# Two-layer transformer trunk with gated mixing, three-branch attention, FFN and embeddings

A Trainium2 kernel in Tile, and a series of changes to it. Each change is traced through the code, then its result is given.

The kernel runs 256 tokens of width 2048 through gated mixing, attention, feed-forward and per-layer embedding steps. Most fp32 matmul operands are split by ScalarE and VectorE into a rounded float32r part and a remainder, and `mm3` sums three TensorE products of those parts in a PSUM bank. Weights stream from HBM in blocks, and `weave` runs a block and then the steps that `PLAN` names for that entry, so statistics, transposes and attention heads are issued between weight blocks. For each head, `scores` builds the weights of two full branches and one compressed branch in a tile `L`, `transposes` turns them around, and `values` of each odd head writes a pair of heads into `oT`. No semaphore is written by hand: the order follows from the reads and writes of tiles in the order of the code.

## The inputs

The reference program's inputs, by name, type and shape:

~~~text
x: float32 [1, 256, 2048]
p: float32 [2, 1, 256, 256]
norm_mix: float32 [2, 2048]
norm_ffn: float32 [2, 2048]
norm_ple: float32 [2, 2048]
a_w_in: float32 [1, 2048, 4096]
a_norm_v: float32 [1, 2048]
a_w_s: float32 [1, 16, 128, 128]
a_b_s: float32 [1, 16, 128]
a_w_out: float32 [1, 2048, 2048]
kv_norm: float32 [2048]
kv_w: float32 [2048, 1536]
k_norm: float32 [3, 128]
cmp_pe_k: float32 [32, 128]
cmp_pe_v: float32 [32, 128]
cmp_wk1: float32 [4096, 256]
cmp_wk2: float32 [256, 128]
cmp_wv1: float32 [4096, 256]
cmp_wv2: float32 [256, 128]
b_w_in: float32 [1, 2048, 2096]
b_q_norm: float32 [1, 128]
b_w_out: float32 [1, 2048, 2048]
rel_bias: float32 [32, 16]
ffn_w_in: float32 [2, 2048, 11264]
ffn_w_out: float32 [2, 5632, 2048]
ple_w: float32 [2, 256, 2048]
ple_gate: float32 [2, 2048, 2048]
~~~

## The kernel

This version passes the check below. Parts that the changes do not touch are left out, as marked.

~~~python
import math
from contextlib import ExitStack
import concourse.bass as bass
import concourse.tile as tile
from concourse import mybir
from concourse.masks import make_identity
from concourse._compat import with_exitstack
F32 = mybir.dt.float32
F32R = mybir.dt.float32r
AF = mybir.ActivationFunctionType
ALU = mybir.AluOpType
AX = mybir.AxisListType
D = 2048
SEQ = 256
TT = 2
P = 128
KD = D // P
FFN = 5632
KF = FFN // P
NC = 512
NCH = D // NC
FCH = FFN // NC
H = 16
HD = 128
G = 2
NB = 32
PLE = 256
EPS = 1e-6
NEG = -1e30
KT = 2
RW = 528
BC = 32
SCALE = HD ** -0.5
Q_CHUNKS = [(0, 3, 432, 48), (3, 4, 512, 0), (7, 3, 384, 0), (10, 3, 384, 0), (13, 3, 384, 0)]
PLAN = {
    "v1": " |  |  | x0 | x1 | sq0 sq1 | sq2 sq3 rs | v0",
    "ple": "e0 x0 | e1 x1 | pj | ",
    "kvc": "e2 | e3 | x2 | x3 |  |  |  | ",
    "kv0": "cT0 |  | kb0 | kb1 | cT1 kb2 | kb3 | kb4 | kb5",
    "kv1": "kb6 | kT0 kb7 | vb0 | kh vb1 | kk vb2 | vb3 | | vb4",
    "q0": "kt vb5 | kT1 | vb6 | vb7 |  | vh | vv | ",
    "q3": " |  |  | qT0 | s0 | s1 | t0 | s2",
    "q7": "t1 |  | v1 qT3 | t2 s3 |  | s4 | t3 | s5",
    "q10": "v3 t4 | s6 | t5 | qT7 | s7 | v5 t6 | s8 | t7",
    "q13": " | s9 | v7 t8 | qT10 | t9 s10 |  | s11 | v9 t10",
    "bo": "s12 | t11 |  | v11 t12 | qT13 | s13 | s14 | t13 | s15 | v13 t14 | t15 | v15",
}
PK_GAIN = 0
PK_KN = 7 * KD
PK_QN = PK_KN + 3
PK_PE = PK_QN + 1
PK_BS = PK_PE + 64
PK_ANY = PK_BS + 16
PK_W = PK_ANY + 1
G_MIX0, G_FFN0, G_PLE0, G_KV, G_MIX1, G_FFN1, G_PLE1 = range(7)
NPAIR = KD // 2
class Pairs:
    def __init__(self, seven, later):
        self.seven, self.later = seven, later
        self.num = [3 if j in seven else 5 if j in later else 2 for j in range(NPAIR)]
        self.off = [sum(self.num[:j]) for j in range(NPAIR)]
        assert sum(self.num) <= EX_N
    def of_unit(self, c):
        return self.seven + tuple(j for j in self.later if c >= self.later[j])
EX_N = 28
FFN_PAIRS = Pairs((2, 4, 6), {0: 2, 1: 3, 5: 1})
PLE_PAIRS = Pairs((), {3: 0, 5: 0, 7: 0})
@with_exitstack
def trunk_kernel(ctx: ExitStack, tc: tile.TileContext, a: dict, out: bass.AP):
    nc = tc.nc
    const = ctx.enter_context(tc.tile_pool(name="const", bufs=1))
    act_p = ctx.enter_context(tc.tile_pool(name="actp", bufs=1))
    tp = ctx.enter_context(tc.tile_pool(name="tp", bufs=2))
    sm = ctx.enter_context(tc.tile_pool(name="sm", bufs=2))
    ps_acc = ctx.enter_context(tc.tile_pool(name="ps_acc", bufs=4, space=bass.MemoryType.PSUM))
    gen = {}
    def open_gen(wide):
        if gen:
            gen["stack"].close()
        gen["stack"] = ctx.enter_context(ExitStack())
        gen["pool"] = gen["stack"].enter_context(
            tc.tile_pool(name="ps_two" if wide else "ps_gen", bufs=2 if wide else 4, space=bass.MemoryType.PSUM))
    open_gen(False)
    dram = ctx.enter_context(tc.tile_pool(name="dram", bufs=1, space=bass.MemoryType.DRAM))
    ident = const.tile([P, P], F32, name="ident")
    make_identity(nc, ident)
    pk = const.tile([P, PK_W + 8], F32, name="pk")
    for c0, c1 in ((0, KD), (KD, PK_W)):
        nc.scalar.dma_start(pk[:, c0:c1], a["pk"][:, c0:c1])
    neg_half = const.tile([P, 16], F32, name="neg_half")
    nc.vector.memset(neg_half, -0.5)
    xp = ctx.enter_context(tc.tile_pool(name="xp", bufs=1, reuse_waits="tile"))
    cur = {}
    def new_x():
        cur["x"] = xp.tile([P, TT, D], F32, tag="x", name="x_sb")
    new_x()
    nc.scalar.activation(neg_half[:, 8:], neg_half[:, :8], AF.Copy)
    def gain(which, k):
        c = PK_GAIN + which * KD + k
        return pk[:, c:c + 1]
    def f32v(t):
        return t.bitcast(F32)
    def split(hi, lo, src, scale=None):
        if scale is None:
            nc.scalar.activation(hi, src, AF.Copy)
            nc.vector.tensor_tensor(lo, src, f32v(hi), ALU.subtract)
        else:
            nc.scalar.activation(hi, src, AF.Copy, scale=scale)
            nc.vector.scalar_tensor_tensor(lo, src, scale, f32v(hi), op0=ALU.mult, op1=ALU.subtract)
    def mm3(ps, lh, ll, rh, rl, start, stop):
        nc.tensor.matmul(ps, lh, rh, start=start, stop=False)
        nc.tensor.matmul(ps, lh, rl, start=False, stop=False)
        nc.tensor.matmul(ps, ll, rh, start=False, stop=stop)
    def open_stream(wide):
        cur["sb"] = es = ExitStack()
        cur["kt"] = 2 * KT if wide else KT
        cur["nblk"] = cur["nw"] = 0
        cur["four"] = cur["want_four"] = False
        for nm in ("raw", "wh", "wl"):
            cur[nm] = es.enter_context(tc.tile_pool(name="w_" + nm, bufs=2 if wide else 4, reuse_waits="tile"))
        cur["third"] = es.enter_context(tc.tile_pool(name="w_third", bufs=1, reuse_waits="tile")) if wide else None
        return es
    def wtile(nm, dt, i):
        pool = cur["third"] if cur["third"] is not None and i % 3 == 0 else cur[nm]
        return pool.tile([P, cur["kt"] * NC], dt, tag=nm, name=nm)
    def acc_bank(nm):
        return ps_acc.tile([P, NC], F32, tag="acc", name=nm)
    def gen_bank(nm):
        return gen["pool"].tile([P, NC], F32, tag="gen", name=nm)
    def two_banks(nm):
        return gen["pool"].tile([P, 2 * NC], F32, tag="two", name=nm)
    def rsqrt_mean(dst, ss, n):
        w = ss.shape[-1]
        ms = sm.tile([P, 16], F32, tag="ms", name="ms")
        pr = ss.shape[0]
        nc.vector.tensor_scalar(ms[:pr, :w], ss, 1.0 / n, EPS, op0=ALU.mult, op1=ALU.add)
        nc.gpsimd.tensor_tensor(dst, ms[:pr, :w], neg_half[:pr, :w], ALU.pow)
    last_load = [None]
# ... lines 139 to 152 left out
    def wpair():
        n = 4 if cur["four"] else 3
        if cur["nw"] % n == 0:
            cur["four"], cur["nw"] = cur["want_four"], 0
        i = cur["nw"]
        cur["nw"] += 1
        if cur["four"]:
            if i % 4 == 0:
                w4 = xp.tile([P, 2, D], F32R, tag="x", name="w4")
                return w4[:, 0, :], w4[:, 1, :]
            i = i % 4 - 1
        return wtile("wh", F32R, i), wtile("wl", F32R, i)
    def wblock(src, off, n, kt=KT, parts=1, gains=None):
        raw = wraw(src, off, kt, n, parts)
        wh, wl = wpair()
        if gains is not None:
            for j in range(kt):
                f = slice(j * n, (j + 1) * n)
                split(wh[:, f], wl[:, f], raw[:, f], gain(gains[0], gains[1] + j))
            return wh, wl
        for i in range(parts):
            f = slice(i * kt * n // parts, (i + 1) * kt * n // parts)
            split(wh[:, f], wl[:, f], raw[:, f])
        return wh, wl
    def gemm_acc(nm):
        return [acc_bank(f"{nm}_{t}") for t in range(TT)]
    def gemm_blocks(accs, acth, actl, src, off, n, nk, parts=1, which=None, extra=None):
        def block(kb, kt):
            pieces = parts if kb == 0 else 1
            wh, wl = wblock(src, off + kb * P * n, n, kt, pieces, None if which is None else (which, kb))
            order = [(t, j) for t in range(TT) for j in range(kt)]
            for t, j in order if pieces == 1 else sorted(order, key=lambda tj: tj[1]):
                cs = slice(t * P, (t + 1) * P)
                k = kb + j
                if extra and (k, t) in extra[2]:
                    form = [ex[:, extra[2][k, t], :] for ex in extra[:2]]
                else:
                    form = acth[:, k, cs], actl[:, k, cs]
                mm3(accs[t][:, :n], form[0], form[1],
                    wh[:, j * n:(j + 1) * n], wl[:, j * n:(j + 1) * n],
                    start=(k == 0), stop=(k == nk - 1))
        return [lambda kb=kb: block(kb, min(cur["kt"], nk - kb)) for kb in range(0, nk, cur["kt"])]
    todo = {}
    def weave(blocks, plan=None):
        plan = plan.split("|") if plan else [""] * len(blocks)
        assert len(plan) == len(blocks)
        for blk, names in zip(blocks, plan):
            blk()
            for nm in names.split():
                todo.pop(nm)()
    def gemm(nm, acth, actl, src, off, n, nk, plan=None, which=None):
        accs = gemm_acc(nm)
        weave(gemm_blocks(accs, acth, actl, src, off, n, nk, which=which), plan)
        return accs
    def big_pair(tag, nm):
        hi = act_p.tile([P, KD, SEQ], F32R, tag=tag + "h", name=nm + "h")
        lo = act_p.tile([P, KD, SEQ], F32R, tag=tag + "l", name=nm + "l")
        return hi, lo
    def x_chunk_stats(ss, c):
        for t in range(TT):
            junk = tp.tile([P, NC], F32, tag="t1", name="junk")
            nc.scalar.activation(junk, cur["x"][:, t, c * NC:(c + 1) * NC], AF.Square,
                                 accum_out=ss[:, t, c:c + 1])
# ... lines 216 to 228 left out
    def new_forms(pool, nm, tag):
        return big_pair(tag, nm) + (pool.tile([P, EX_N, P], F32R, tag="exh", name="exh", align_bytes=512),
                                    pool.tile([P, EX_N, P], F32R, tag="exl", name="exl", align_bytes=512))
    def x_chunk_forms(dst, which, c, pairs=FFN_PAIRS):
        hi, lo, exh, exl = dst
        for j in (2 * c, 2 * c + 1):
# ... lines 235 to 240 left out
            f = tp.tile([P, 8, P], F32, tag="t2", name="f")
            for i in range(2):
                nc.scalar.activation(f[:, 2 * i:2 * i + 2, :].rearrange("p t s -> p (t s)"),
                                     pt[:, i * SEQ:(i + 1) * SEQ], AF.Copy, scale=gain(which, k + i))
            e, ne = pairs.off[j], pairs.num[j]
            if j not in pairs.seven and j not in pairs.later:
                nc.vector.tensor_tensor(f[:, 4:6, :], f[:, 0:4:2, :], f[:, 1:4:2, :], ALU.subtract)
            else:
                if j in pairs.later:
                    ne = 4
                    nc.vector.tensor_tensor(f[:, 4:6, :], f[:, 0:4:2, :], f[:, 1:4:2, :], ALU.subtract)
                    split(exh[:, e + 4, :], exl[:, e + 4, :], f[:, 1, :])
                else:
                    nc.vector.tensor_tensor(f[:, 4, :], f[:, 0, :], f[:, 1, :], ALU.subtract)
                a0, a1, b0, b1 = (f[:, i, :] for i in range(4))
                s2, s4 = (f[:, 2 + ne + i, :] for i in range(2))
                nc.vector.scalar_tensor_tensor(a1, a1, -1.0, b1, op0=ALU.mult, op1=ALU.subtract)
                nc.vector.scalar_tensor_tensor(s2, a1, -1.0, a0, op0=ALU.mult, op1=ALU.subtract)
                nc.vector.tensor_tensor(s4, b0, s2, ALU.subtract)
            split(hi[:, k:k + 2, :].rearrange("p k s -> p (k s)"), lo[:, k:k + 2, :].rearrange("p k s -> p (k s)"),
                  f[:, 0:4, :].rearrange("p f s -> p (f s)"))
            split(exh[:, e:e + ne, :], exl[:, e:e + ne, :], f[:, 4:4 + ne, :])
    def new_ss():
        return sm.tile([P, TT, NCH], F32, tag="ss", name="ss")
    def finish_rstd(ss):
        tot = sm.tile([P, TT], F32, tag="tot", name="tot")
        nc.vector.tensor_reduce(tot, ss, axis=AX.X, op=ALU.add)
        r = sm.tile([P, TT], F32, tag="rstd", name="rstd")
        rsqrt_mean(r, tot, D)
        return r
    def add_to_x(accs, c):
        for t in range(TT):
            xs = cur["x"][:, t, c * NC:(c + 1) * NC]
            nc.vector.tensor_tensor(xs, accs[t], xs, ALU.add)
    def mid_T(dst, k0, src):
        hi, lo = dst
        for kk in range(0, 4, 2):
            pt = gen_bank("mT")
            for j in range(2):
                for t in range(TT):
                    nc.tensor.transpose(pt[:, j * SEQ + t * P:j * SEQ + (t + 1) * P],
                                        src[:, t, (kk + j) * P:(kk + j + 1) * P], ident)
            dsth = hi[:, k0 + kk:k0 + kk + 2, :].rearrange("p k s -> p (k s)")
            dstl = lo[:, k0 + kk:k0 + kk + 2, :].rearrange("p k s -> p (k s)")
            split(dsth, dstl, pt)
    xd = dram.tile([P, TT, D], F32, name="xd")
    def spill_x(c):
        cs = slice(c * NC, (c + 1) * NC)
        nc.gpsimd.dma_start(xd[:, :, cs], cur["x"][:, :, cs])
    CH_D = D * NC
    open_stream(False)
    hT = big_pair("h", "hA")
    def load_xT(kk, parts=1):
        xt = tp.tile([P, KT * SEQ], F32, tag="t0", name="xt")
        for i in range(parts):
            f = slice(i * KT * SEQ // parts, (i + 1) * KT * SEQ // parts)
            nc.sync.dma_start(xt[:, f], a["xT"][:, kk * SEQ:(kk + KT) * SEQ][:, f])
        for j in range(KT):
            split(hT[0][:, kk + j, :], hT[1][:, kk + j, :], xt[:, j * SEQ:(j + 1) * SEQ],
                  gain(G_MIX0, kk + j))
    def load_x(t):
        with tc.issue_after(last_load[0].ins):
            nc.sync.dma_start(cur["x"][:, t, :], a["x"][t * P:(t + 1) * P, :])
    bias_rep = dram.tile([BC, H, RW], F32, name="bias_rep")
    def load_bias():
        both = tp.tile([33, RW + H], F32, tag="t1", name="tbl")
        oh, tbl = both[:, :RW], both[:, RW:]
        nc.vector.memset(tbl, 1.0)
        with tc.issue_after(last_load[0].ins):
            nc.sync.dma_start(tbl[:NB, :], a["rel"])
            nc.sync.dma_start(oh, a["onehot"])
        return tbl, oh
    def prepare_bias(tbl, oh):
        rt = tp.tile([H, RW], F32, tag="t0", name="rt")
        for hs in (slice(0, RW // 2), slice(RW // 2, RW)):
            pr = gen_bank("pr")
            nc.tensor.matmul(pr[:H, :RW // 2], tbl, oh[:, hs], start=True, stop=True)
            nc.vector.tensor_copy(rt[:, hs], pr[:H, :RW // 2])
        d0 = dram.tile([H, RW], F32, name="d0")
        nc.sync.dma_start(d0, rt)
        d0v = d0[:, :]
        nc.sync.dma_start(bias_rep, bass.AP(tensor=d0v.tensor, offset=d0v.offset,
                                            ap=[[0, BC], [RW, H], [1, RW]]))
    with ExitStack() as actx:
        ap_ = actx.enter_context(tc.tile_pool(name="ap", bufs=1))
        v_sb = ap_.tile([P, TT, D], F32, name="v_sb")
        gv = ap_.tile([P, D], F32, name="gv")
# ... lines 328 to 330 left out
        def v_out(c, accs):
            for t in range(TT):
                vs = v_sb[:, t, c * NC:(c + 1) * NC]
                nc.scalar.activation(vs, accs[t], AF.Gelu_apprx_tanh, scale=rs[0][:, t:t + 1])
                junk = tp.tile([P, NC], F32, tag="t1", name="junk")
                nc.scalar.activation(junk, vs, AF.Square, accum_out=ssv[:, t, c:c + 1])
# ... lines 337 to 339 left out
        for b, blk in enumerate(blks):
            blk()
            if b + 1 < len(blks):
                load_xT((b + 1) * KT)
        todo["x0"], todo["x1"] = lambda: load_x(0), lambda: load_x(1)
        for cc in range(NCH):
            todo[f"sq{cc}"] = lambda cc=cc: x_chunk_stats(ss, cc)
        todo["rs"] = lambda: rs.append(finish_rstd(ss))
        todo["v0"] = lambda: v_out(0, accs0)
        accs = gemm("v1", hT[0], hT[1], a["a_w_in"], (NCH + 1) * CH_D, NC, KD, PLAN["v1"])
        v_out(1, accs)
        with tc.issue_after(last_load[0].ins):
# ... lines 352 to 359 left out
        for c in range(NCH):
            accs = gemm(f"u{c}", hT[0], hT[1], a["a_w_in"], c * CH_D, NC, KD)
            u = tp.tile([P, TT, NC], F32, tag="t0", name="u")
            for t in range(TT):
                nc.scalar.activation(u[:, t, :], accs[t], AF.Gelu_apprx_tanh, scale=rs[:, t:t + 1])
            ws = ap_.tile([P, 4, P], F32, tag="ws", name="ws", bufs=2)
# ... lines 366 to 369 left out
            wsh = ap_.tile([P, 4, P], F32R, tag="wsh", name="wsh", bufs=2)
            wsl = ap_.tile([P, 4, P], F32R, tag="wsl", name="wsl", bufs=2)
            split(wsh, wsl, ws)
            vh = tp.tile([P, TT, NC], F32R, tag="t1", name="vh")
            vl = tp.tile([P, TT, NC], F32R, tag="t2", name="vl")
            for t in range(TT):
                vs = v_sb[:, t, c * NC:(c + 1) * NC]
                nc.vector.scalar_tensor_tensor(vs, vs, rv[:, t:t + 1], gv[:, c * NC:(c + 1) * NC],
                                               op0=ALU.mult, op1=ALU.mult)
                split(vh[:, t, :], vl[:, t, :], vs)
            for gg in range(0, 4, 2):
# ... lines 381 to 395 left out
    exp = xctx.enter_context(tc.tile_pool(name="exp", bufs=1, side="right", reuse_waits="tile"))
# ... lines 397 to 411 left out
    def block_unit(c, forms, win, pairs, early=()):
# ... lines 413 to 418 left out
        def prod(b, j, form, wh, wl, s, stop):
            if b not in bank:
                bank[b] = (gen_bank if b in (1, 6, 7) else acc_bank)(f"p{b}")
            ws = slice(s * NC, (s + 1) * NC)
            mm3(bank[b], form[0], form[1], wh[:, ws], wl[:, ws], b not in done, stop)
            done.add(b)
        def plain(k, t):
            return hi[:, k, t * P:(t + 1) * P], lo[:, k, t * P:(t + 1) * P]
        def extra(e):
            return exh[:, e, :], exl[:, e, :]
        for at_, j in enumerate(order):
# ... lines 430 to 436 left out
            if j in pairs7:
                s3, s2, s4 = (extra(e + i) for i in ((0, 2, 3) if j in pairs.later else (0, 1, 2)))
                t13 = tp.tile([P, 2, NC], F32, tag="t2", name="t13")
                nc.vector.tensor_tensor(t13, r[:, 1:3], r[:, 0:1].to_broadcast([P, 2, NC]), ALU.subtract)
                t24 = tp.tile([P, 2, NC], F32, tag="t2", name="t24")
# ... lines 442 to 467 left out
    def add(o, p, i):
        nc.vector.tensor_tensor(o, p, i, ALU.add)
    def ffn_unit(c, forms, win, rstd, early=()):
        bank = block_unit(c, forms, win, FFN_PAIRS, early)
        rs = rstd[0]
        A = tp.tile([P, TT, NC], F32, tag="t0", name="gt")
        B = tp.tile([P, TT, NC], F32, tag="t1", name="up")
        nc.scalar.activation(A[:, 0], bank[1], AF.Copy)
        add(B[:, 0], bank[6], A[:, 0])
        add(B[:, 1], bank[7], B[:, 0])
# ... lines 478 to 480 left out
        nc.scalar.activation(A[:, 1], A[:, 1], AF.Silu, scale=rs[:, 1:2])
        nc.vector.tensor_tensor(B, bank[5].unsqueeze(1).to_broadcast([P, TT, NC]), B, ALU.add)
        nc.vector.scalar_tensor_tensor(B[:, 1], B[:, 1], rs[:, 1:2], A[:, 1], op0=ALU.mult, op1=ALU.mult)
        add(B[:, 0], bank[3], B[:, 0])
        nc.vector.scalar_tensor_tensor(B[:, 0], B[:, 0], rs[:, 0:1], A[:, 0], op0=ALU.mult, op1=ALU.mult)
        return B
    def ffn(layer, hT, ss, which, which_next):
# ... lines 488 to 497 left out
        def out_job(p, c, nT):
# ... lines 499 to 503 left out
            if nT is None:
                part = tp.tile([P, TT, NC], F32, tag="t0", name="part")
                for t in range(TT):
                    nc.scalar.activation(part[:, t, :], accs[t], AF.Copy)
                nc.gpsimd.dma_start(xd[:, :, cs], part, accum_op=ALU.add)
            else:
# ... lines 510 to 534 left out
    def ple(layer, hT, ss, done):
        rs = finish_rstd(ss)
        pt = tp.tile([P, 2, SEQ], F32, tag="t1", name="pt")
        with tc.issue_after(last_load[0].ins):
            nc.sync.dma_start(pt, a["pT"][layer])
        pth = tp.tile([P, 2, SEQ], F32R, tag="t1", name="pth")
        ptl = tp.tile([P, 2, SEQ], F32R, tag="t0", name="ptl")
# ... lines 542 to 544 left out
        def embed(c):
            pj = [gen_bank("pj") for _ in range(TT)]
            for blk in gemm_blocks(pj, pth, ptl, a["ple_w"][layer], c * PLE * NC, NC, 2):
                blk()
            return pj
        def sigmoid(sg, t, src):
            nc.scalar.activation(sg[:, t], src, AF.Sigmoid, scale=rs[:, t:t + 1])
        def add_embedded(c, t, pj, sg):
            for hs in (slice(0, NC // 2), slice(NC // 2, NC)):
                nc.vector.tensor_tensor(sg[:, t, hs], pj[t][:, hs], sg[:, t, hs], ALU.mult)
                xs = cur["x"][:, t, c * NC + hs.start:c * NC + hs.stop]
                nc.vector.tensor_tensor(xs, sg[:, t, hs], xs, ALU.add)
        def unit(u, early=()):
            bank = block_unit(u, hT, gate, pairs, early)
            pj = embed(2 * u), embed(2 * u + 1)
            A = tp.tile([P, TT, NC], F32, tag="t0", name="sgA")
            B = tp.tile([P, TT, NC], F32, tag="t1", name="sgB")
            nc.scalar.activation(A[:, 0], bank[1], AF.Copy)
            add(B[:, 0], bank[6], A[:, 0])
            add(B[:, 1], bank[7], B[:, 0])
# ... lines 565 to 567 left out
            sigmoid(A, 1, A[:, 1])
            nc.vector.tensor_tensor(B, bank[5].unsqueeze(1).to_broadcast([P, TT, NC]), B, ALU.add)
            sigmoid(B, 1, B[:, 1])
            add(B[:, 0], bank[3], B[:, 0])
            sigmoid(B, 0, B[:, 0])
            def out(i):
                for t in range(TT):
                    add_embedded(2 * u + i, t, pj[i], (B, A)[i])
            return [lambda: out(0), lambda: done(2 * u), lambda: out(1), lambda: done(2 * u + 1)]
        steps = unit(0)
        if layer == 0:
            todo["e2"], todo["x2"], todo["e3"], todo["x3"] = unit(1, steps)
            return
        todo["e0"], todo["x0"], todo["e1"], todo["x1"] = steps
        rows = {(2 * j, 1): pairs.off[j] + 4 for j in pairs.later}
        for c in range(2, NCH):
            accs = gemm_acc(f"pg{c}")
            blks = gemm_blocks(accs, hT[0], hT[1], gate, c * CH_D, NC, KD, extra=(hT[2], hT[3], rows))
            pjs = []
            todo["pj"] = lambda: pjs.extend(embed(c))
            weave(blks, PLAN["ple"] if c == 2 else "pj |  |  | ")
            sg = tp.tile([P, TT, NC], F32, tag="t0", name="sg")
            for t in range(TT):
# ... lines 591 to 597 left out
    def after_ple0(c):
        x_chunk_T(hT2, None, c)
        x_chunk_stats(ss2, c)
# ... lines 601 to 605 left out
    with ExitStack() as bctx:
        bp = bctx.enter_context(tc.tile_pool(name="bp", bufs=1))
        places = {"cmp": bctx.enter_context(ExitStack())}
        cmp_p = places["cmp"].enter_context(tc.tile_pool(name="cmpp", bufs=1))
        def att():
            if "at" not in places:
                places["cmp"].close()
                places["at"] = bctx.enter_context(tc.tile_pool(name="at", bufs=2))
            return places["at"]
        KTW = 2 * SEQ + 16
        KTh = bp.tile([P, G, KTW], F32R, name="KTh")
        KTl = bp.tile([P, G, KTW], F32R, name="KTl")
        Vh = bp.tile([P, 2, TT, G, HD], F32R, name="Vh")
        Vl = bp.tile([P, 2, TT, G, HD], F32R, name="Vl")
        VC = bp.tile([P, G, HD], F32R, name="VC")
        brv = bias_rep[:, :, :]
        sel = bp.tile([60, 30], F32, name="sel")
        nc.vector.tensor_tensor(sel, ident[:60, :30], ident[:60, 30:60], ALU.add)
        zeros = bp.tile([P, 68], F32, name="zeros")
        nc.vector.memset(zeros, 0.0)
        w2 = bp.tile([P, 2, 2, HD], F32, name="w2")
        nc.gpsimd.dma_start(w2, a["cmp_w2"])
        def compress_steps(kv):
            st = {}
            def part(b):
# ... lines 631 to 642 left out
                if b == 7:
                    st["hid"] = tp.tile([60, NC], F32, tag="t2", name="hid")
                    nc.vector.tensor_copy(st["hid"], ph[:60, :])
            def hidden():
# ... lines 647 to 651 left out
                if kv == 1:
                    rep = st["rep"] = tp.tile([P, 2, G, P], F32, tag="t2", name="rep")
                    nc.vector.memset(rep, 0.0)
                    for j in range(2):
                        nc.scalar.activation(rep[:, j].rearrange("p g (i m) -> p g i m", i=4)[:, :, :3, :15],
                                             pt[:, j * 32:j * 32 + 30].rearrange("p (g m) -> p g m", g=G).unsqueeze(2)
                                             .to_broadcast([P, G, 3, 15]), AF.Gelu_apprx_tanh)
                    return
                st["hidT"] = sm.tile([P, 2, 32], F32, tag="hidT", name="hidT_sb")
                nc.scalar.activation(st["hidT"][:, :, :30], pt[:, :64].rearrange("p (j m) -> p j m", j=2)[:, :, :30],
                                     AF.Gelu_apprx_tanh)
            def keys():
                po = gen_bank("cmpo")
                for j in range(2):
                    nc.tensor.matmul(po[:30, :HD], st["hidT"][:, j, :30], w2[:, 0, j, :], start=(j == 0), stop=(j == 1))
                kc = st["kc"] = tp.tile([30, HD], F32, tag="t2", name="kc")
                nc.vector.tensor_copy(kc, po[:30, :HD])
                junk = tp.tile([30, HD], F32, tag="t2", name="junk")
                ssc = sm.tile([30, 1], F32, tag="ssc", name="ssc")
                nc.scalar.activation(junk, kc, AF.Square, accum_out=ssc)
                rc = sm.tile([30, 1], F32, tag="rc", name="rc")
                rsqrt_mean(rc, ssc, HD)
                nc.vector.tensor_scalar(kc, kc, rc, None, op0=ALU.mult)
            def keys_T():
                pk2 = gen_bank("kcT")
                nc.tensor.transpose(pk2[:, :30], st["kc"], ident[:30, :30])
                kct = sm.tile([P, G, 16], F32, tag="kct", name="kct")
                nc.vector.memset(kct, 0.0)
                nc.vector.tensor_scalar(kct[:, :, :15], pk2[:, :30].rearrange("p (g j) -> p g j", g=G),
                                        pk[:, PK_KN:PK_KN + 1], None, op0=ALU.mult)
                split(KTh[:, :, :16], KTl[:, :, :16], kct)
            def values():
                po = gen_bank("cmpo")
                for g in range(G):
                    for j in range(2):
                        nc.tensor.matmul(po[:, g * HD:(g + 1) * HD], st["rep"][:, j, g, :],
                                         w2[:, 1, j, :], start=(j == 0), stop=(j == 1))
                pov = po[:, :G * HD].rearrange("p (g d) -> p g d", g=G)
                nc.scalar.activation(VC, pov, AF.Copy)
                nc.vector.tensor_tensor(VC[32:64], pov[32:64], f32v(VC[32:64]), ALU.subtract)
            return ([lambda b=b: part(b) for b in range(8)],
                    [hidden, keys, keys_T] if kv == 0 else [hidden, values])
        def kv_proc(br, accs):
            kr = tp.tile([P, TT, G, HD], F32, tag="t0", name="kr")
            for t in range(TT):
                r1 = rs[:, t:t + 1]
                nc.scalar.activation(kr[:, t].rearrange("p g d -> p (g d)"), accs[t][:, :256], AF.Copy, scale=r1)
                split(Vh[:, br, t].rearrange("p g d -> p (g d)"), Vl[:, br, t].rearrange("p g d -> p (g d)"),
                      accs[t][:, 256:], r1)
            sq = tp.tile([P, TT * G, HD], F32, tag="t2", name="sqk")
            krf = kr.rearrange("p t g d -> p (t g) d")
            nc.scalar.activation(sq, krf, AF.Square)
            ssk = sm.tile([P, 12], F32, tag="ssk", name="ssk")[:, :4]
            nc.vector.tensor_reduce(ssk, sq, axis=AX.X, op=ALU.add)
            rk = sm.tile([P, 4], F32, tag="rk", name="rk")
            rsqrt_mean(rk, ssk, HD)
            nc.vector.tensor_tensor(krf, krf, rk.unsqueeze(2).to_broadcast([P, 4, HD]), ALU.mult)
            def k_T():
                pt = gen_bank("ksT")
                for g in range(G):
                    for t in range(TT):
                        nc.tensor.transpose(pt[:, g * SEQ + t * P:g * SEQ + (t + 1) * P], kr[:, t, g, :], ident)
                for t in range(TT):
                    bs = slice(16 + t * 256 + br * P, 16 + t * 256 + (br + 1) * P)
                    split(KTh[:, :, bs], KTl[:, :, bs], pt.rearrange("p (g t s) -> p g t s", g=G, t=TT)[:, :, t],
                          pk[:, PK_KN + 1 + br:PK_KN + 2 + br])
            return k_T
        cmpT = [None, None]
        def cmp_proc(accs):
            kvc = tp.tile([P, TT, NC], F32, tag="t0", name="kvc")
            for t in range(TT):
                nc.scalar.activation(kvc[:, t, :], accs[t], AF.Copy, scale=rs[:, t:t + 1])
            def c_T(kv):
                pt = gen_bank("kvT")
                for g in range(G):
                    for t in range(TT):
                        nc.tensor.transpose(pt[:, g * SEQ + t * P:g * SEQ + (t + 1) * P],
                                            kvc[:, t, kv * 256 + g * HD:kv * 256 + (g + 1) * HD], ident)
                Tf = tp.tile([P, 32, 30], F32, tag="t2", name="Tf")
                for half in range(2):
                    pe = pk[:, PK_PE + kv * 32 + half * 16:PK_PE + kv * 32 + half * 16 + 16]
                    for g in range(G):
                        src = pt[:, g * SEQ:(g + 1) * SEQ].rearrange("p (j l) -> p l j", l=16)
                        nc.vector.tensor_tensor(Tf[:, half * 16:(half + 1) * 16, g * 15:(g + 1) * 15],
                                                src[:, :, half:half + 15],
                                                pe.unsqueeze(2).to_broadcast([P, 16, 15]), ALU.add)
                T = cmpT[kv] = cmp_p.tile([P, 32 * 60 + 68], F32R, tag=f"T{kv}", name="T", align_bytes=512)
                Tv = T[:, :32 * 60].rearrange("p (l m) -> p l m", m=60)
                split(Tv[:, :, :30], Tv[:, :, 30:], Tf)
                nc.vector.tensor_copy(T[:, 32 * 60:], zeros)
            return [lambda: c_T(0), lambda: c_T(1)]
        accs = gemm("kvc", hT2[0], hT2[1], a["kv_w"], 0, NC, KD, PLAN["kvc"], G_KV)
        rs = finish_rstd(ss2)
        todo["cT0"], todo["cT1"] = cmp_proc(accs)
        for kv, names in ((0, ("kh", "kk", "kt")), (1, ("vh", "vv"))):
            parts, steps = compress_steps(kv)
            for b in range(8):
                todo[f"{'kv'[kv]}b{b}"] = parts[b]
            todo.update(zip(names, steps))
        accs = gemm("kv0", hT2[0], hT2[1], a["kv_w"], CH_D, NC, KD, PLAN["kv0"], G_KV)
        todo["kT0"] = kv_proc(0, accs)
        accs = gemm("kv1", hT2[0], hT2[1], a["kv_w"], 2 * CH_D, NC, KD, PLAN["kv1"], G_KV)
        todo["kT1"] = kv_proc(1, accs)
        gates = bp.tile([P, H, 6], F32, name="gates")
        oT = []
        pair = {}
        def attn_steps(h, qh, ql, e):
            g = h // (H // G)
            st = {}
            def scores():
                S = two_banks("s")
                q1h, q1l = qh[:, e, P:], ql[:, e, P:]
                q0h, q0l = qh[:, e, :P], ql[:, e, :P]
                mm3(S[:, 224:512], q1h, q1l, KTh[:, g, :288], KTl[:, g, :288], True, True)
                mm3(S[:, 512:752], q1h, q1l, KTh[:, g, 288:], KTl[:, g, 288:], True, True)
                mm3(S[:, 752:], q0h, q0l, KTh[:, g, :272], KTl[:, g, :272], True, True)
                bias = att().tile([P, 416], F32, tag="bias", name="bias", align_bytes=128, bufs=3)
# ... lines 769 to 772 left out
                L = att().tile([P, 896], F32, tag="L", name="L", align_bytes=128)
                L1 = L[:, :512].rearrange("p (k b s) -> p k b s", k=2, b=2)
                LC = L[:, 864:896].rearrange("p (b s) -> p b s", b=2)
# ... lines 776 to 779 left out
                b0 = bias[:, P:SEQ]
                rows = [(4, LC[:, 0], S[:, 224:240], bias[:, 16:272].rearrange("p (i r) -> p i r", r=16)[:, :, 15]),
                        (0, L1[:, :, 0], s1v[:, :, 0], b1), (1, L1[:, :, 1], s1v[:, :, 1], b1),
                        (5, LC[:, 1], S[:, 752:768], bias[:, 144:400].rearrange("p (i r) -> p i r", r=16)[:, :, 15]),
                        (2, L0[:, 0], s0v[:, 0], b0), (3, L0[:, 1], s0v[:, 1], b0)]
                nmx = att().tile([P, 6], F32, tag="nmx", name="nmx")
                sums = att().tile([P, 6], F32, tag="sums", name="sums")
                for r, lv, sv_, bv in rows:
                    nc.vector.tensor_tensor_reduce(out=lv, in0=sv_, in1=bv, scale=-1.0, scalar=3e38,
                                                   op0=ALU.add, op1=ALU.min, accum_out=nmx[:, r:r + 1])
                    nc.scalar.activation(lv, lv, AF.Exp, bias=nmx[:, r:r + 1], scale=-1.0,
                                         accum_out=sums[:, r:r + 1])
                rr = att().tile([P, 6], F32, tag="rr", name="rr")
                nc.vector.reciprocal(rr, sums)
                nc.vector.tensor_tensor(rr, rr, gates[:, h, :], ALU.mult)
                lc = L[:, 864:896]
                nc.vector.tensor_tensor(LC, LC, rr[:, 4:6].unsqueeze(2).to_broadcast([P, 2, 16]), ALU.mult)
                nc.scalar.activation(L[:, 512:576].bitcast(F32R).rearrange("p (i m) -> p i m", i=2),
                                     lc.unsqueeze(1).to_broadcast([P, 2, 32]), AF.Copy)
                nc.vector.tensor_tensor(L1, L1, rr[:, 0:2].unsqueeze(1).unsqueeze(3).to_broadcast([P, 2, 2, P]),
                                        ALU.mult)
                nc.vector.tensor_tensor(L0, L0, rr[:, 2:4].unsqueeze(2).to_broadcast([P, 2, P]), ALU.mult)
                nc.vector.tensor_tensor(L[:, 576:608], lc, L[:, 512:544], ALU.subtract)
                st["L"] = L
            def transposes():
                L = st["L"]
                pab = two_banks("pab")
                pa, pb = pab[:, :NC], pab[:, NC:]
                for b in range(2):
                    nc.tensor.transpose(pa[:, b * SEQ:b * SEQ + P], L[:, 608 + b * P:608 + (b + 1) * P], ident)
                    nc.tensor.transpose(pa[:, b * SEQ + P:(b + 1) * SEQ], L[:, b * P:(b + 1) * P], ident)
                    nc.tensor.transpose(pb[:, b * P:(b + 1) * P], L[:, 256 + b * P:256 + (b + 1) * P], ident)
                    nc.tensor.transpose(pb[:, 384 - b * P:512 - b * P], L[:, 512 + b * 16:640 + b * 16], ident)
                par = h % 2
                if par == 0:
                    pair["bh"] = att().tile([P, 2, 4, P], F32R, tag="pbh", name="pbh", align_bytes=128, bufs=1)
                    pair["bl"] = att().tile([P, 2, 2, P], F32R, tag="pbl", name="pbl", align_bytes=128, bufs=1)
                    for nm in ("pah", "pal"):
                        pair[nm] = att().tile([P, 2, 2, SEQ], F32R, tag=nm, name=nm, align_bytes=128, bufs=1)
                split(*(pair[nm][:, par].rearrange("p b s -> p (b s)") for nm in ("pah", "pal")), pa)
                bh = pair["bh"][:, par].rearrange("p j s -> p (j s)")
                nc.scalar.activation(bh, pb, AF.Copy)
                nc.vector.tensor_tensor(pair["bl"][:, par].rearrange("p j s -> p (j s)"), pb[:, :SEQ],
                                        f32v(bh[:, :SEQ]), ALU.subtract)
            def values():
                if not oT:
# ... lines 826 to 840 left out
        def q_proc(accs, h0, nh, n, c0):
            q = tp.tile([P, TT, 4, HD], F32, tag="t0", name="q")
            for t in range(TT):
                nc.scalar.activation(q[:, t, :nh, :], accs[t][:, c0:n].rearrange("p (h d) -> p h d", d=HD),
                                     AF.Copy, scale=rs[:, t:t + 1])
            if c0:
                for t in range(TT):
                    gp = accs[t][:, :48].rearrange("p (h b) -> p h b", b=3)
                    o = 2 - 2 * t
                    nc.scalar.activation(gates[:, :, o:o + 2], gp[:, :, 1:3], AF.Sigmoid, scale=rs[:, t:t + 1])
                    nc.scalar.activation(gates[:, :, 5 - t:6 - t], gp[:, :, 0:1], AF.Sigmoid, scale=rs[:, t:t + 1])
                nc.vector.tensor_scalar(gates[:, :, 5], gates[:, :, 5], pk[:, PK_ANY:PK_ANY + 1], None, op0=ALU.mult)
            sq = tp.tile([P, TT, 4, HD], F32, tag="t0", name="sqq")
            nc.scalar.activation(sq[:, :, :nh, :], q[:, :, :nh, :], AF.Square)
            ssq = sm.tile([P, TT, 4], F32, tag="ssq", name="ssq")
            nc.vector.memset(ssq, 1.0)
            nc.vector.tensor_reduce(ssq[:, :, :nh], sq[:, :, :nh, :], axis=AX.X, op=ALU.add)
            rq = sm.tile([P, TT, 4], F32, tag="rq", name="rq")
            rsqrt_mean(rq.rearrange("p t h -> p (t h)"), ssq.rearrange("p t h -> p (t h)"), HD)
            for t in range(TT):
                nc.vector.scalar_tensor_tensor(q[:, t, :nh, :], q[:, t, :nh, :], SCALE,
                                               rq[:, t, :nh].unsqueeze(2).to_broadcast([P, nh, HD]),
                                               op0=ALU.mult, op1=ALU.mult)
            qh = tp.tile([P, 4, SEQ], F32R, tag="t1", name="qh")
            ql = tp.tile([P, 4, SEQ], F32R, tag="t2", name="ql")
            def q_T():
                pts = two_banks("qT")
                for e in range(nh):
                    for t in range(TT):
                        nc.tensor.transpose(pts[:, e * SEQ + t * P:e * SEQ + (t + 1) * P], q[:, t, e, :], ident)
                for e0 in range(0, nh, 2):
                    ne = min(2, nh - e0)
                    split(qh[:, e0:e0 + ne, :].rearrange("p e s -> p (e s)"),
                          ql[:, e0:e0 + ne, :].rearrange("p e s -> p (e s)"), pts[:, e0 * SEQ:(e0 + ne) * SEQ],
                          pk[:, PK_QN:PK_QN + 1])
            return q_T, [attn_steps(h0 + e, qh, ql, e) for e in range(nh)]
        off = 0
        for h0, nh, n, c0 in Q_CHUNKS:
            if h0 == 3:
                open_gen(True)
            accs = gemm(f"q{h0}", hT2[0], hT2[1], a["b_w_in"], off, n, KD, PLAN[f"q{h0}"], G_MIX1)
            off += D * n
            todo[f"qT{h0}"], heads = q_proc(accs, h0, nh, n, c0)
            for e, (scores, transposes, values) in enumerate(heads):
                todo.update({f"s{h0 + e}": scores, f"t{h0 + e}": transposes})
                if (h0 + e) % 2:
                    todo[f"v{h0 + e}"] = values
        acc2 = [gemm_acc(f"bo{c}") for c in range(2)]
        blk2 = [gemm_blocks(acc2[c], oT[0], oT[1], a["b_w_out"], c * CH_D, NC, KD) for c in range(2)]
        weave(blk2[0][:6] + blk2[1][:6], PLAN["bo"])
        open_gen(False)
    assert not todo
    xctx = ExitStack()
    exp = xctx.enter_context(tc.tile_pool(name="exp", bufs=1, side="right", reuse_waits="tile"))
    hT = new_forms(exp, "hF1", "big")
    ss = new_ss()
    for c in range(NCH):
        if c < 2:
            accs = acc2[c]
            blks = blk2[c][6:]
        else:
            accs = gemm_acc(f"bo{c}")
            blks = gemm_blocks(accs, oT[0], oT[1], a["b_w_out"], c * CH_D, NC, KD)
        weave(blks)
        add_to_x(accs, c)
        spill_x(c)
# ... lines 907 to 912 left out
    def store(c):
        for t in range(TT):
            nc.scalar.dma_start(out[t * P:(t + 1) * P, c * NC:(c + 1) * NC], cur["x"][:, t, c * NC:(c + 1) * NC])
# ... lines 916 to 918 left out
def _tiled(w, widths=None):
    import numpy as np
    K, N = w.shape
    widths = widths or [NC] * (N // NC)
    flat = np.empty(K * N, dtype=w.dtype)
    o = c0 = 0
    for n in widths:
        blk = flat[o:o + K * n].reshape(K // (P * KT), P, KT, n)
        blk[...] = w[:, c0:c0 + n].reshape(K // (P * KT), KT, P, n).transpose(0, 2, 1, 3)
        o += K * n
        c0 += n
    return flat
def _paired(w):
    import numpy as np
    K, N = w.shape
    w = w.reshape(K // (2 * P), 2, P, 2, N // 2 // NC, NC)[:, :, :, ::-1]
    return np.ascontiguousarray(w.transpose(4, 0, 1, 2, 3, 5)).reshape(-1)
def _paired_chunks(w):
    import numpy as np
    K, N = w.shape
    w = w.reshape(K // (2 * P), 2, P, N // (2 * NC), 2, NC)
    return np.ascontiguousarray(w.transpose(3, 0, 1, 2, 4, 5)).reshape(-1)
def _buckets(dist):
    import numpy as np
    n = np.maximum(dist, 0)
    me = NB // 2
    nf = np.maximum(n, 1).astype(np.float32)
    large = me + (np.log(nf / np.float32(me)) / np.float32(math.log(128 / me)) * np.float32(NB - me)).astype(np.int32)
    return np.where(n < me, n, np.minimum(large, NB - 1))
def _onehot():
    import numpy as np
    dist = 255 - np.arange(RW)
    cols = np.arange(RW)
    ok = dist >= 0
    oh = np.zeros((NB + 1, RW), np.float32)
    oh[_buckets(dist)[ok], cols[ok]] = 1.0
    oh[NB, cols[~ok]] = NEG
    return oh
def _layout(i):
    import numpy as np
    A = {k: np.asarray(v) for k, v in i.items()}
# ... lines 960 to 986 left out
    r["cmp_w2"] = np.ascontiguousarray(
        np.stack([A[n].reshape(2, P, HD) for n in ("cmp_wk2", "cmp_wv2")]).transpose(2, 0, 1, 3))
    w = A["b_w_in"][0]
    wq = np.concatenate([w[:, D:], w[:, :D]], axis=1)
# ... lines 991 to 999 left out
def kernel(**inputs):
# ... lines 1001 to 1005 left out
    aps = {k[3:]: nc.dram_tensor(k, v.shape, mybir.dt.from_np(v.dtype), kind="ExternalInput").ap()
           for k, v in arrays.items()}
    out = nc.dram_tensor("out", (SEQ, D), F32, kind="ExternalOutput").ap()
# ... lines 1009 to 1013 left out
~~~

## The check

Each version is built for the chip and then run in the instruction-level simulator with its race detector on. The run must end, and the outputs must be finite and agree with the reference within bounds. A version can fail by a data race (a PSUM bank conflict among them), a semaphore race, a deadlock, NaN or inf, wrong values, a read of memory that it has not written, or a refusal by the build. The simulator fills memory that was never written with NaN and refuses most reads of bytes that still belong to an earlier tile. Tile gives a tile its slot at its first write; tiles of one tag take their slots in the order in which the code first writes them, while other ready work may be reordered; a deadlock over slots is found when the kernel is built.

## Change 1, to the kernel above

~~~diff
--- before.py
+++ after.py
@@ -39,11 +39,11 @@
     "kv0": "cT0 |  | kb0 | kb1 | cT1 kb2 | kb3 | kb4 | kb5",
     "kv1": "kb6 | kT0 kb7 | vb0 | kh vb1 | kk vb2 | vb3 | | vb4",
     "q0": "kt vb5 | kT1 | vb6 | vb7 |  | vh | vv | ",
-    "q3": " |  |  | qT0 | s0 | s1 | t0 | s2",
-    "q7": "t1 |  | v1 qT3 | t2 s3 |  | s4 | t3 | s5",
-    "q10": "v3 t4 | s6 | t5 | qT7 | s7 | v5 t6 | s8 | t7",
-    "q13": " | s9 | v7 t8 | qT10 | t9 s10 |  | s11 | v9 t10",
-    "bo": "s12 | t11 |  | v11 t12 | qT13 | s13 | s14 | t13 | s15 | v13 t14 | t15 | v15",
+    "q3": " |  | n0 | qT0 | s0 | s1 | t0 | s2",
+    "q7": "t1 | n3 | v1 qT3 | t2 s3 |  | s4 | t3 | s5",
+    "q10": "v3 | t4 | s6 | n7 t5 | qT7 | v5 | s7 | t6",
+    "q13": "s8 | t7 | s9 | n10 v7 | qT10 | t8 | s10 | t9",
+    "bo": "s11 | v9 | t10 | n13 s12 t11 | qT13 | v11 t12 | s13 | s14 | t13 s15 | v13 t14 | t15 | v15",
 }
 PK_GAIN = 0
 PK_KN = 7 * KD
@@ -857,10 +857,11 @@
             nc.vector.tensor_reduce(ssq[:, :, :nh], sq[:, :, :nh, :], axis=AX.X, op=ALU.add)
             rq = sm.tile([P, TT, 4], F32, tag="rq", name="rq")
             rsqrt_mean(rq.rearrange("p t h -> p (t h)"), ssq.rearrange("p t h -> p (t h)"), HD)
-            for t in range(TT):
-                nc.vector.scalar_tensor_tensor(q[:, t, :nh, :], q[:, t, :nh, :], SCALE,
-                                               rq[:, t, :nh].unsqueeze(2).to_broadcast([P, nh, HD]),
-                                               op0=ALU.mult, op1=ALU.mult)
+            def q_norm():
+                for t in range(TT):
+                    nc.vector.scalar_tensor_tensor(q[:, t, :nh, :], q[:, t, :nh, :], SCALE,
+                                                   rq[:, t, :nh].unsqueeze(2).to_broadcast([P, nh, HD]),
+                                                   op0=ALU.mult, op1=ALU.mult)
             qh = tp.tile([P, 4, SEQ], F32R, tag="t1", name="qh")
             ql = tp.tile([P, 4, SEQ], F32R, tag="t2", name="ql")
             def q_T():
@@ -873,14 +874,14 @@
                     split(qh[:, e0:e0 + ne, :].rearrange("p e s -> p (e s)"),
                           ql[:, e0:e0 + ne, :].rearrange("p e s -> p (e s)"), pts[:, e0 * SEQ:(e0 + ne) * SEQ],
                           pk[:, PK_QN:PK_QN + 1])
-            return q_T, [attn_steps(h0 + e, qh, ql, e) for e in range(nh)]
+            return q_norm, q_T, [attn_steps(h0 + e, qh, ql, e) for e in range(nh)]
         off = 0
         for h0, nh, n, c0 in Q_CHUNKS:
             if h0 == 3:
                 open_gen(True)
             accs = gemm(f"q{h0}", hT2[0], hT2[1], a["b_w_in"], off, n, KD, PLAN[f"q{h0}"], G_MIX1)
             off += D * n
-            todo[f"qT{h0}"], heads = q_proc(accs, h0, nh, n, c0)
+            todo[f"n{h0}"], todo[f"qT{h0}"], heads = q_proc(accs, h0, nh, n, c0)
             for e, (scores, transposes, values) in enumerate(heads):
                 todo.update({f"s{h0 + e}": scores, f"t{h0 + e}": transposes})
                 if (h0 + e) % 2:
~~~

The change moves the scaling of `q` by `rq` and `SCALE` into a step `q_norm`, run from `PLAN` as `n0` to `n13`, and places later attention steps elsewhere among the weight blocks. Two things are to be checked: whether each `q_norm` is issued before the `q_T` of its chunk, and whether each block of `blk2` is issued after the `values` steps that write the `oT` rows it reads.

Each chunk registers its step as `n{h0}` after its own `gemm`, so `n0` exists when `PLAN["q3"]` starts. In every plan the step stands one entry before its transpose: `n0 | qT0`, `n3 | v1 qT3`, `n7 t5 | qT7`, `n10 v7 | qT10`, `n13 s12 t11 | qT13`. `q_T` therefore transposes a scaled `q` in all five chunks.

`weave` calls `blk()` first and only then the names of that entry. A projection has 8 planned entries for `KD` = 16, so a block covers two k, and `blk2[c][i]` reads `oT` rows 2i and 2i + 1, the heads whose pair step is `v{2i+1}`. The woven list is `blk2[0][:6] + blk2[1][:6]`, entries 0 to 11.

Entry 4 is `blk2[0][4]`, which needs `v9`; that ran in entry 1. Entry 5 is `blk2[0][5]`, which reads rows 10 and 11. Their writer `v11` is named in entry 5 itself, so it is issued after the block. Dependences follow code order, so that write even waits for the read. The matmuls read bytes of `oT` that no step has written.

Verdict: it reads memory that it has not written, or goes out of bounds.

Result: the version read memory that it had not written, or went out of bounds.

~~~text
RuntimeError: Attempt to read data for sbuf tensor oTh_9640 (id: 1397) accessed memory that's potentially conflicting with
  - hP0h_7025 (line 208, id: 1000)
~~~

## Change 2, to the kernel above

~~~diff
--- before.py
+++ after.py
@@ -792,14 +792,12 @@
                 rr = att().tile([P, 6], F32, tag="rr", name="rr")
                 nc.vector.reciprocal(rr, sums)
                 nc.vector.tensor_tensor(rr, rr, gates[:, h, :], ALU.mult)
-                lc = L[:, 864:896]
-                nc.vector.tensor_tensor(LC, LC, rr[:, 4:6].unsqueeze(2).to_broadcast([P, 2, 16]), ALU.mult)
-                nc.scalar.activation(L[:, 512:576].bitcast(F32R).rearrange("p (i m) -> p i m", i=2),
-                                     lc.unsqueeze(1).to_broadcast([P, 2, 32]), AF.Copy)
                 nc.vector.tensor_tensor(L1, L1, rr[:, 0:2].unsqueeze(1).unsqueeze(3).to_broadcast([P, 2, 2, P]),
                                         ALU.mult)
                 nc.vector.tensor_tensor(L0, L0, rr[:, 2:4].unsqueeze(2).to_broadcast([P, 2, P]), ALU.mult)
-                nc.vector.tensor_tensor(L[:, 576:608], lc, L[:, 512:544], ALU.subtract)
+                nc.vector.tensor_tensor(L[:, 512:608].rearrange("p (i b s) -> p i b s", i=3, b=2),
+                                        LC.unsqueeze(1).to_broadcast([P, 3, 2, 16]),
+                                        rr[:, 4:6].unsqueeze(1).unsqueeze(3).to_broadcast([P, 3, 2, 16]), ALU.mult)
                 st["L"] = L
             def transposes():
                 L = st["L"]
~~~

The change drops the in-place scaling of `LC`, the rounded copy and the subtraction, and fills `L[:, 512:608]` with one multiply of `LC` by `rr[:, 4:6]`, repeated three times. Two things are to be checked: whether the three blocks, multiplied by the matching rows of `VC`, sum to the weighted value once, and whether every later reader of the compressed weights finds them scaled by `rr[:, 4:6]`.

The one multiply writes w = e·rr into columns 512:544, 544:576 and 576:608 alike. `rep` repeats the 15 compressed positions at columns 0, 32 and 64, so `po` holds the same value v in three row blocks. `nc.scalar.activation(VC, pov, AF.Copy)` rounds them to v_hi, and only `VC[32:64]` is then replaced, by v − v_hi.

The products are w·v_hi, w·(v − v_hi) and w·v_hi. The first two already make w·v; the third adds it almost once more. The third block was meant for the remainder of the weight: the removed lines stored the rounded w_hi twice and then `lc` minus w_hi. With a full weight there, the compressed branch counts twice.

`LC` itself, `L[:, 864:896]`, now stays unscaled. `transposes` reads columns 0:512, 512:656 and 608:864, and nothing in it reaches 864. Its only compressed weights are those in 512:608, scaled once, so this place holds. The doubled sum still goes into each head's output beside the two other branches, which keep their proper weight.

Verdict: it gives wrong values.

Result: the version gave wrong values.

~~~text
output 0 (1, 256, 2048): relative error 2.052e-01 (under 2e-2 is asked for); farthest at (0, 141, 1163): 29.73811149597168 for 8.189797401428223
~~~

## Change 3, to the kernel above

~~~diff
--- before.py
+++ after.py
@@ -39,11 +39,11 @@
     "kv0": "cT0 |  | kb0 | kb1 | cT1 kb2 | kb3 | kb4 | kb5",
     "kv1": "kb6 | kT0 kb7 | vb0 | kh vb1 | kk vb2 | vb3 | | vb4",
     "q0": "kt vb5 | kT1 | vb6 | vb7 |  | vh | vv | ",
-    "q3": " |  |  | qT0 | s0 | s1 | t0 | s2",
-    "q7": "t1 |  | v1 qT3 | t2 s3 |  | s4 | t3 | s5",
-    "q10": "v3 t4 | s6 | t5 | qT7 | s7 | v5 t6 | s8 | t7",
-    "q13": " | s9 | v7 t8 | qT10 | t9 s10 |  | s11 | v9 t10",
-    "bo": "s12 | t11 |  | v11 t12 | qT13 | s13 | s14 | t13 | s15 | v13 t14 | t15 | v15",
+    "q3": " |  | n0 | qT0 | s0 | s1 | t0 | s2",
+    "q7": "t1 | n3 | v1 qT3 | t2 s3 |  | s4 | t3 | s5",
+    "q10": "v3 | t4 | s6 | n7 t5 | qT7 | v5 | s7 | t6",
+    "q13": "s8 | t7 | s9 | n10 v7 | qT10 | t8 | s10 | t9",
+    "bo": "s11 | v9 | t10 | n13 s12 t11 | qT13 | v11 t12 | s13 | s14 | t13 s15 | v13 t14 | t15 | v15",
 }
 PK_GAIN = 0
 PK_KN = 7 * KD
@@ -857,10 +857,11 @@
             nc.vector.tensor_reduce(ssq[:, :, :nh], sq[:, :, :nh, :], axis=AX.X, op=ALU.add)
             rq = sm.tile([P, TT, 4], F32, tag="rq", name="rq")
             rsqrt_mean(rq.rearrange("p t h -> p (t h)"), ssq.rearrange("p t h -> p (t h)"), HD)
-            for t in range(TT):
-                nc.vector.scalar_tensor_tensor(q[:, t, :nh, :], q[:, t, :nh, :], SCALE,
-                                               rq[:, t, :nh].unsqueeze(2).to_broadcast([P, nh, HD]),
-                                               op0=ALU.mult, op1=ALU.mult)
+            def q_norm():
+                for t in range(TT):
+                    nc.vector.scalar_tensor_tensor(q[:, t, :nh, :], q[:, t, :nh, :], SCALE,
+                                                   rq[:, t, :nh].unsqueeze(2).to_broadcast([P, nh, HD]),
+                                                   op0=ALU.mult, op1=ALU.mult)
             qh = tp.tile([P, 4, SEQ], F32R, tag="t1", name="qh")
             ql = tp.tile([P, 4, SEQ], F32R, tag="t2", name="ql")
             def q_T():
@@ -873,21 +874,21 @@
                     split(qh[:, e0:e0 + ne, :].rearrange("p e s -> p (e s)"),
                           ql[:, e0:e0 + ne, :].rearrange("p e s -> p (e s)"), pts[:, e0 * SEQ:(e0 + ne) * SEQ],
                           pk[:, PK_QN:PK_QN + 1])
-            return q_T, [attn_steps(h0 + e, qh, ql, e) for e in range(nh)]
+            return q_norm, q_T, [attn_steps(h0 + e, qh, ql, e) for e in range(nh)]
         off = 0
         for h0, nh, n, c0 in Q_CHUNKS:
             if h0 == 3:
                 open_gen(True)
             accs = gemm(f"q{h0}", hT2[0], hT2[1], a["b_w_in"], off, n, KD, PLAN[f"q{h0}"], G_MIX1)
             off += D * n
-            todo[f"qT{h0}"], heads = q_proc(accs, h0, nh, n, c0)
+            todo[f"n{h0}"], todo[f"qT{h0}"], heads = q_proc(accs, h0, nh, n, c0)
             for e, (scores, transposes, values) in enumerate(heads):
                 todo.update({f"s{h0 + e}": scores, f"t{h0 + e}": transposes})
                 if (h0 + e) % 2:
                     todo[f"v{h0 + e}"] = values
         acc2 = [gemm_acc(f"bo{c}") for c in range(2)]
         blk2 = [gemm_blocks(acc2[c], oT[0], oT[1], a["b_w_out"], c * CH_D, NC, KD) for c in range(2)]
-        weave(blk2[0][:6] + blk2[1][:6], PLAN["bo"])
+        weave(blk2[0][:5] + blk2[1][:5] + [blk2[0][5], blk2[1][5]], PLAN["bo"])
         open_gen(False)
     assert not todo
     xctx = ExitStack()
~~~

The change makes the scaling of `q` a planned step `q_norm`, respaces the attention steps in `PLAN`, and issues the sixth block of both `blk2` lists last in the weave. Two things are to be checked: whether every `blk2` block follows the `values` steps that write the `oT` rows it reads, and whether each pair's `values` step precedes the next even head's `transposes`, which takes the single-buffered `pair` tiles.

`weave` runs a block and then its entry's names. A projection has 8 planned entries for `KD` = 16, so `blk2[c][i]` reads `oT` rows 2i and 2i + 1 and needs `v{2i+1}`. `v1` to `v7` run in `PLAN["q7"]` to `PLAN["q13"]`, before any of these blocks. `v9` is in entry 1 of `PLAN["bo"]`, while block 4 of the two lists stands at entries 4 and 9. `v11` is in entry 5, while the two sixth blocks stand at entries 10 and 11. `blk2[c][6:]` runs after the weave, hence after `v13` and `v15` in entries 9 and 11. Each list keeps its own rising order of k, so the start and stop of each accumulation stay in place.

The tiles `pbh`, `pbl`, `pah` and `pal` have `bufs=1` and are renewed by each even head. The plans give v1 before t2, v3 before t4, v5 before t6, v7 before t8, v9 before t10, v11 before t12 and v13 before t14. Even in the entry `v11 t12`, the `values` step is first. Each pair is consumed before its slot and its entry in `pair` are taken over. Each `n` step stands one entry before its `qT`, and the order of the `s` and `t` steps never leaves more than two `L` tiles open, which the pool's `bufs=2` holds.

Verdict: it passes the check.

Result: the version passed the check.

## Change 4, to the kernel above

~~~diff
--- before.py
+++ after.py
@@ -857,10 +857,11 @@
             nc.vector.tensor_reduce(ssq[:, :, :nh], sq[:, :, :nh, :], axis=AX.X, op=ALU.add)
             rq = sm.tile([P, TT, 4], F32, tag="rq", name="rq")
             rsqrt_mean(rq.rearrange("p t h -> p (t h)"), ssq.rearrange("p t h -> p (t h)"), HD)
-            for t in range(TT):
-                nc.vector.scalar_tensor_tensor(q[:, t, :nh, :], q[:, t, :nh, :], SCALE,
-                                               rq[:, t, :nh].unsqueeze(2).to_broadcast([P, nh, HD]),
-                                               op0=ALU.mult, op1=ALU.mult)
+            def q_norm():
+                for t in range(TT):
+                    nc.vector.scalar_tensor_tensor(q[:, t, :nh, :], q[:, t, :nh, :], SCALE,
+                                                   rq[:, t, :nh].unsqueeze(2).to_broadcast([P, nh, HD]),
+                                                   op0=ALU.mult, op1=ALU.mult)
             qh = tp.tile([P, 4, SEQ], F32R, tag="t1", name="qh")
             ql = tp.tile([P, 4, SEQ], F32R, tag="t2", name="ql")
             def q_T():
~~~

The change wraps the loop that multiplies `q` by `SCALE` and `rq` in a local function `q_norm` inside `q_proc`, and alters nothing else. Two things are to be checked: whether the slot of each `rq` tile is free when a later chunk writes its own, and whether `q` has been multiplied by `SCALE` and `rq` when `q_T` transposes it.

`rq` has tag "rq" in the pool `sm`, which has `bufs=2`, and five chunks each write one. Its writer is `rsqrt_mean`, whose last instruction is the `nc.gpsimd.tensor_tensor` with `ALU.pow`. That write is now the only access to the tile, so each slot becomes free after it and the third chunk's `rq` finds one. No wait can remain open here.

The multiply by `SCALE` and `rq` stood directly in `q_proc`. It now stands in the body of `q_norm`, and a function body issues instructions only when it is called. No line calls `q_norm`: `q_proc` returns `q_T` and the list from `attn_steps`, the loop over `Q_CHUNKS` registers only these, and `PLAN` names no such step.

`q_T` therefore transposes `q` as the first activation left it, scaled by `rs` alone. The `split` there applies only `pk[:, PK_QN:PK_QN + 1]`. `SCALE` is 128 ** -0.5, about 0.088, and each head's reciprocal root mean square is missing too. The scores of all 16 heads enter `AF.Exp` with the wrong size, and the softmax weights come out wrong.

Verdict: it gives wrong values.

Result: the version gave wrong values.

~~~text
output 0 (1, 256, 2048): relative error 6.392e-02 (under 2e-2 is asked for); farthest at (0, 51, 1023): -7.153613090515137 for 5.03004264831543
~~~
